# A change to a kernel

A Trainium2 kernel in raw Bass. Each change is traced through the code before it is run; then its result is given, and at the end why.

## The inputs

From the reference program:

~~~python
D_MODEL = 1024
BATCH = 1
SEQ = 256
DEPTH = 2
CTX_LEN = 256
GRID_W = 64
GLA_HEADS = 4
GLA_DK = 64
GLA_DV = 128
GLA_KW = GLA_HEADS * GLA_DK
GLA_VW = GLA_HEADS * GLA_DV
DECAY_RANK = 16
GATE_NORMALIZER = 16.0
CHUNK = 64
CONV_CH = D_MODEL - GLA_VW
CONV_K = 3
MIX_W = GLA_VW + CONV_CH
PROJ_SIZES = (GLA_KW, GLA_KW, GLA_VW, GLA_VW, DECAY_RANK, DECAY_RANK, CONV_CH, CONV_CH, CONV_CH)
PROJ_W = sum(PROJ_SIZES)
D_FF = 2816
N_EXPERTS = 8
TOP_K = 2
D_FF_EXPERT = 3584
N_DENSE = (DEPTH + 1) // 2
N_MOE = DEPTH // 2
EPS = 1e-6
kernel_name = "hybrid_gla_shortconv_moe_dit"
_drawn_inputs = setup_inputs
def setup_inputs(seed: int = 0) -> dict:
    key = jax.random.key(seed)
    ks = iter(jax.random.split(key, 32))
    nrm = lambda shape, scale: jax.random.normal(next(ks), shape, jnp.float32) * scale
    gain = lambda shape: 1.0 + nrm(shape, 0.02)
    d = D_MODEL
    return {
        "x": nrm((BATCH, SEQ, d), 1.0),
        "c": nrm((BATCH, d), 1.0),
        "ctx": nrm((BATCH, CTX_LEN, d), 1.0),
        "c_ctx": nrm((d,), 1.0),
        "w_mod": nrm((DEPTH, d, 6 * d), d ** -0.5),
        "b_mod": nrm((DEPTH, 6 * d), 0.02),
        "g_mix_pre": gain((DEPTH, d)),
        "g_mix_post": gain((DEPTH, d)),
        "w_in": nrm((DEPTH, d, PROJ_W), d ** -0.5),
        "w_decay": nrm((DEPTH, 2, DECAY_RANK, GLA_KW), DECAY_RANK ** -0.5),
        "b_decay": nrm((DEPTH, 2, GLA_KW), 0.5),
        "gla_norm": gain((DEPTH, GLA_DV)),
        "conv_w": nrm((DEPTH, CONV_K, CONV_CH), CONV_K ** -0.5),
        "w_out": nrm((DEPTH, MIX_W, d), MIX_W ** -0.5),
        "g_ffn_pre": gain((DEPTH, d)),
        "g_ffn_post": gain((DEPTH, d)),
        "w1": nrm((N_DENSE, d, D_FF), d ** -0.5),
        "w3": nrm((N_DENSE, d, D_FF), d ** -0.5),
        "w2": nrm((N_DENSE, D_FF, d), D_FF ** -0.5),
        "w_router": nrm((N_MOE, d, N_EXPERTS), d ** -0.5),
        "e_w1": nrm((N_MOE, N_EXPERTS, d, D_FF_EXPERT), d ** -0.5),
        "e_w3": nrm((N_MOE, N_EXPERTS, d, D_FF_EXPERT), d ** -0.5),
        "e_w2": nrm((N_MOE, N_EXPERTS, D_FF_EXPERT, d), D_FF_EXPERT ** -0.5),
    }
def setup_inputs(seed=0):
    import zlib
    import numpy as np
    out = dict(_drawn_inputs(seed))
    spreads = {}
    factors = {'gla_norm': 4.047}
    for name, (base, spread) in spreads.items():
        noise = np.random.default_rng([zlib.crc32(name.encode()), seed]).standard_normal(out[name].shape)
        drawn = base * np.exp(spread * noise) if base else spread * noise
        out[name] = __import__('jax').numpy.asarray(drawn.astype(out[name].dtype))
    for name, factor in factors.items():
        out[name] = (out[name] * factor).astype(out[name].dtype)
    return out
~~~

## The kernel

This version passes the check below. Parts that the changes do not touch are left out, as marked.

~~~python
from contextlib import ExitStack
from itertools import islice
import numpy as np
import concourse.bass as bass
from concourse import mybir
F32 = mybir.dt.float32
BF16 = mybir.dt.bfloat16
F32R = mybir.dt.float32r
I32 = mybir.dt.int32
U8 = mybir.dt.uint8
ALU = mybir.AluOpType
ACT = mybir.ActivationFunctionType
# ... lines 13 to 16 left out
KD = D // P
CTX, SEQ = 256, 256
TOK = CTX + SEQ
TT = SEQ // P
DEPTH = 2
HEADS, DK, DV = 4, 64, 128
RT = HEADS * DK // P
RANK = 16
CHUNK = 64
NCH = TOK // CHUNK
NG = TOK // P
GATE_NORM = 16.0
EPS = 1e-6
DFF = 2816
JF = DFF // P
NE = 8
DFE = 3584
JE = DFE // P
LEVELS = [32, 16, 8, 4, 2, 1]
COL = {"qk": 0, "v": 512, "g": 1024, "a": 1536, "B": 1568, "C": 2080, "h": 2592}
BM, GMP, GMO, GFP, GFO, BD, GN, CW, CC, CX = 0, 48, 56, 64, 72, 80, 84, 85, 97, 105
VROWS = 113
MODS = {"start": ((0, 0), (0, 1), (0, 2), (0, 3)), "keys": ((0, 4), (0, 5)), "added": ((0, 6), (0, 7)),
        "states": ((0, 8), (0, 9)), "outputs": ((0, 10), (0, 11), (1, 0)), "residual": ((1, 1), (1, 2)),
        "entry": ((1, 3),), "second": ((1, 4), (1, 5)), "entry1": ((1, 6),), "keys1": ((1, 7), (1, 8)),
        "states1": ((1, 9),), "last": ((1, 10), (1, 11))}
SLOTS = 4
CHUNKW = KD * 512
IN_AT = SLOTS * CHUNKW
HIGH_AT = IN_AT + KD * TOK
ROWS_AT = HIGH_AT + 3 * KD * P
RINGW = ROWS_AT + 1024
UNITS = 2 * JF
PAIRS = KD // 2
IN_UNITS = []
for L_ in range(DEPTH):
    IN_UNITS += [("qk", L_, p) for p in range(PAIRS)] + [("v", L_, p) for p in range(PAIRS)]
    IN_UNITS += [("g", L_, m) for m in range(4)] + [(w, L_, i) for i in range(4) for w in "ChB"]
    IN_UNITS += [("y", L_, m) for m in range(KD)]
PAIR_UNITS = [unit for unit in IN_UNITS if unit[0] in ("qk", "v") and unit[2] < PAIRS - 1]
IN_AT_UNIT = {unit: u for u, unit in enumerate(IN_UNITS)}
BLK = 512
# ... lines 59 to 65 stand in the diff
ROUNDS = [2 * KD // (4 // len(blocks)) for blocks in SPANS]
def gate_up(s):
    return [("gu", s, i) for i in range(ROUNDS[s])]
def downs(s):
    return [("dn", b, i) for b in SPANS[s] for i in range(2)]
ORDER = sum([gate_up(s) + (downs(s - 1) if s else []) for s in range(NS)], []) + downs(NS - 1)
PLACE = {piece: n for n, piece in enumerate(ORDER)}
PER = len(ORDER)
HIGHS = 3
STEPS = 2 * NB
SUMS = [(t, half) for half in range(2) for t in range(2)]
def big_step(b, t):
    blocks = SPANS[b // 2]
    return 4 * (b // 2) + t * len(blocks) + b % 2
gates_end = [("gu", s, ROUNDS[s] - 2) for s in range(NS)]
ups_end = [("gu", s, ROUNDS[s] - 1) for s in range(NS)]
turns_at = {("gu", s, ROUNDS[s] // 2 - 1): SPANS[s - 1] for s in range(1, NS)}
turns_at["dn", NB - 3, 1] = SPANS[NS - 1]
def lay_out(nc, eng, tag, count_of, few, few_end, mid, big, rest):
    root = nc.cur_bb
    chosen = count_of(eng, 0)
    eng.br_cond(chosen < FEW + 1, f"{tag}_few0", f"{tag}_wide0")
    nc.switch_bb(f"{tag}_wide0", parent=root)
    eng.br_cond(chosen < P + 1, f"{tag}_mid0", f"{tag}_big0")
    for e in range(NE):
        if e:
            nc.switch_bb(f"{tag}_to_mid{e}", parent=root)
            few_end(e - 1)
            eng.br(f"{tag}_mid{e}")
        nc.switch_bb(f"{tag}_mid{e}", parent=root)
        narrow_next = eng.mark_branch_hint_location() if e + 1 < NE else None
        mid(e)
        eng.br(f"{tag}_done{e}")
        done = nc.switch_bb(f"{tag}_done{e}", parent=root)
        if e + 1 < NE:
            chosen = count_of(eng, e + 1)
            eng.br_cond(chosen < FEW + 1, f"{tag}_few{e + 1}", f"{tag}_wide{e + 1}").branch_hint(narrow_next)
            wide = nc.switch_bb(f"{tag}_wide{e + 1}", parent=done)
            eng.br_cond(chosen < P + 1, f"{tag}_over{e + 1}", f"{tag}_big{e + 1}")
            nc.switch_bb(f"{tag}_over{e + 1}", parent=wide)
            eng.br(f"{tag}_mid{e + 1}")
# ... lines 107 to 134 left out
def plan():
# ... lines 136 to 142 left out
    def mods(place, banks=None):
        at = [0]
        def nxt():
            at[0] += 1
            return rot() if banks is None else banks[(at[0] - 1) % len(banks)]
        chunks = MODS[place]
        for n, ch in enumerate(chunks):
            use(("mrow", *ch), nxt(), ("mod", *ch))
            if n:
                use(("mcol", *chunks[n - 1]), nxt())
        use(("mcol", *chunks[-1]), nxt())
# ... lines 154 to 157 left out
    for n, ch in enumerate(start):
        use(("mrow", *ch), rot(), ("mod", *ch))
        if n:
            use(("mcol", *start[n - 1]), rot())
        if n == 2:
            use(("ssq", 0), 4)
    use(("mcol", *start[-1]), rot())
    for L in range(DEPTH):
# ... lines 166 to 237 left out
def hybrid_backbone(nc, x, c, ctx_in, c_ctx, w_mod, b_mod, g_mix_pre, g_mix_post, w_in, w_decay, b_decay, gla_norm,
# ... lines 239 to 260 left out
    for ch in chunk_order:
        i = min(range(SLOTS), key=lambda s: -1 if last_chunk[s] is None else chunk_last[last_chunk[s]])
# ... lines 263 to 266 left out
    with ExitStack() as stack:
# ... lines 268 to 275 left out
        ring, ring_r = sb_twice("ring", [P, RINGW])
        xT = sb("xT", [P, KD, TOK])
        hT, x_low = sb_twice("hT", [P, KD, TOK])
# ... lines 279 to 283 left out
        norms, norms_r = sb_twice("norms", [P, 6, TOK])
        sq, rs, tmp = norms[:, 0:2, :], norms[:, 2:4, :], norms[:, 4:6, :]
# ... lines 286 to 290 left out
        vecs = sb("vecs", [P, DEPTH, VROWS])
        modv = sb("modv", [P, DEPTH, 6, KD, 2])
# ... lines 293 to 303 left out
        def part(at, *dims, of=work):
            n = int(np.prod(dims))
            a = of[:, at:at + n]
# ... lines 307 to 309 left out
                a = a.rearrange("p (a b c) -> p a b c", a=dims[0], b=dims[1])
            if len(dims) == 4:
                a = a.rearrange("p (a b c d) -> p a b c d", a=dims[0], b=dims[1], c=dims[2])
            return a
        in_high = part(IN_AT, KD, TOK, of=ring_r)
        in_w_high = part(HIGH_AT, 3, KD * P, of=ring_r)
        mrow = ring[:, ROWS_AT:ROWS_AT + 512]
        wdec = ring[:, ROWS_AT + 512:ROWS_AT + 1024].rearrange("p (l n) -> p l n", l=DEPTH)
        qT = part(0, RT, TOK)
        kT = part(1024, RT, TOK)
        vtok = part(2048, NG, HEADS * DV)
        la = part(4096, 2, RT, TOK)
        kdt = part(4096, 2, NG, HEADS * DK)
        cum = part(6144, 2, RT, TOK)
        lvl = part(8192, 2, 2, RT, TOK)
        att = part(12288, 4, 4, P)
        a2 = work[:, 12288:12288 + 2 * TOK].rearrange("p (a b) -> p a b", a=2)
        states = hT[:, :, :].rearrange("p a b -> p (a b)").rearrange("p (d c r v) -> p d c r v", d=2, c=NCH, r=RT)
        ffh = part(0, JF, TOK)
        w_high = part(0, 3, KD, P, of=work_r)
        w2_parts = [part(at_, 3, 512, of=of) for of, at_ in ((ring_r, HIGH_AT), (ring_r, HIGH_AT + 1536), (work_r, 0),
                                                             (work_r, 1536))]
        w2_high, ff_high, ff_low = [[words[:, n, :] for words in w2_parts] for n in range(3)]
        def unit_high(u):
            return in_w_high[:, u - 3].rearrange("p (k n) -> p k n", k=KD) if 3 <= u < 6 else w_high[:, u % 3]
        htok = part(0, TT, D)
        xsel = part(2048, KD, P)
        xsel_high = part(0, KD, P, of=work_r)
        xsel_low = part(1024, KD, P, of=work_r)
        xsel2 = part(JF * TOK + 1024, KD, P)
        yslot = part(5120, 2, D)
        swt = part(7168, 2, SEQ)
        swt_up = part(7680, SEQ)
        swt2 = part(7936, SEQ)
        selg = part(8192, 2, TT, 256)
        selw = part(9216, 2, TT, 256)
        yacc = part(3072, TT, D)
        gate_diag, gate_rows = xT[:, :, 0:P], xT[:, :, P:2 * P]
        esg = part(10240, 2, BLK)
        slotno = part(13312, 256)
        before = part(13568, P)
# ... lines 351 to 363 stand in the diff
        xrow = mixT[:, :, :].rearrange("p a b -> p (a b)").rearrange("p (t d) -> p t d", t=NG)
        iota_i = work[:, 1024:1024 + P].bitcast(I32)
        iota_j = work[:, 1152:1152 + P].bitcast(I32)
        ixor = work[:, 1280:1280 + P].bitcast(I32)
        iota_t = work[:, 1408:1408 + TOK].bitcast(I32)
        iota_r = work[:, 1920:1921].bitcast(I32)
        itmp = work[:, 2048:2048 + P]
        iota_s = work[:, 12288:12288 + 256].bitcast(I32)
        iota_b = work[:, 12544:12544 + P].bitcast(I32)
        iota_e = work[:, 12672:12672 + NE * NE].bitcast(I32)
        osb = hT[:, :, :].rearrange("p a b -> p (a b)").rearrange("p (t d) -> p t d", t=NG)
        def slot(name, of=ring):
            i = slot_of[name]
            return of[:, i * CHUNKW:(i + 1) * CHUNKW]
        tile_ready = sem("tile_ready")
        mod_order = [name[1:] for name, _, _ in uses if name[0] == "mrow"]
        drained = [sem(f"bank{i}_drained") for i in range(8)]
        chunk_in = [sem(f"chunk_in{i}") for i in range(SLOTS)]
        rows_in = sem("rows_in")
        consts_in = [sem(f"consts_in{i}") for i in range(DEPTH)]
        router_in = sem("router_in")
        wdec_in = sem("wdec_in")
        vrow_clear = sem("vrow_clear")
        iota_done = sem("iota_done")
        consts_done = sem("consts_done")
        csil_ready = sem("csil_ready")
        sq_ready = sem("sq_ready")
        sq_used = sem("sq_used")
        rs_ready = sem("inverse_rms_ready")
        scaled = sem("scaled")
        mod_ready = sem("mod_ready")
        h_ready = sem("h_ready")
        high_row = sem("high_row")
        res_ready = sem("res_ready")
        lnz_ready = sem("lnz_ready")
        cum_ready = sem("cum_ready")
        diff_ready = sem("diff_ready")
        decay_ready = sem("decay_ready")
        level_ready = sem("level_ready")
        state_diff = sem("state_diff")
        state_exp = sem("state_exp")
# ... lines 405 to 422 left out
        sums_clear = sem("sums_clear")
        piece_in = [sem(f"piece_in{i}") for i in range(ESLOTS)]
        piece_free = [sem(f"piece_free{i}") for i in range(ESLOTS)]
# ... lines 426 to 479 left out
        def wait_tile(eng, name):
            eng.wait_ge(tile_ready, tile_at[name] + 1)
        def wait_drained(eng, name):
            eng.wait_ge(drained[bank_of[name]], nth_of[name] + 1)
        def drains(ins, name):
            ins.then_inc(drained[bank_of[name]], 1)
        def bank(name):
            return ps[bank_of[name]]
        def first_col(L):
            return 0 if L == 0 else CTX
        def unit_weights(u, of=ring):
            j = u // 2
            w = slot(("ff", j // 2), of).rearrange("p (w k n) -> p w k n", w=2, k=KD)
            return w[:, u % 2, :, (j % 2) * P:(j % 2 + 1) * P]
        def unit_tile(u):
            return ("ffu" if u % 2 else "ffg", u // 2)
        def in_chunk(u):
            kind, L, i = IN_UNITS[u]
            return ("wo", L, i // 4) if kind == "y" else (kind, L)
        def in_words(u, of=ring):
            kind, L, i = IN_UNITS[u]
            ch = in_chunk(u)
            w = slot(ch, of).rearrange("p (k n) -> p k n", k=KD)
            if kind in ("qk", "v"):
                return w[:, 2 * i:2 * i + 2, :]
            return w[:, :, (i % 4) * P:(i % 4 + 1) * P]
        def in_high_words(u):
            k, n = in_words(u).shape[1:]
            return in_w_high[:, u % 3, 0:k * n].rearrange("p (k n) -> p k n", k=k)
        def wait_used(eng, u):
            kind, L, i = IN_UNITS[u]
            if IN_UNITS[u] in PAIR_UNITS:
                eng.wait_ge(pair_used, PAIR_UNITS.index(IN_UNITS[u]) + 1)
            elif kind == "qk":
                wait_tile(eng, ("k", L, RT - 1))
            elif kind == "v":
                wait_tile(eng, ("v", L, NG - 1))
            else:
                wait_tile(eng, (kind, L, i))
        def wait_step_used(eng, d):
            if d % JF == JF - 1:
                wait_tile(eng, ("y2", 4 * (d // JF) + 3))
            else:
                eng.wait_ge(w2_used, d - d // JF + 1)
        def piece(e, key):
            at_ = e * PER + PLACE[key]
# ... lines 526 to 531 stand in the diff
            eng.wait_ge(piece_in[s], 16 * (turn_ + 1))
        free_count = [0] * ESLOTS
        freed_by = {}
        for e_ in range(NE):
            for key_ in ORDER:
                s_ = piece(e_, key_)[0]
                kind_, n_, i_ = key_
                if kind_ == "gu" and i_ == ROUNDS[n_] - 2:
                    freed_by[e_, key_] = (egate_ready, e_ * STEPS + 2 * SPANS[n_][-1] + 2)
                elif kind_ == "gu" and i_ == ROUNDS[n_] - 1:
                    freed_by[e_, key_] = (gu_ready, e_ * STEPS + 2 * SPANS[n_][-1] + 2)
                elif key_ == ("dn", NB - 1, 1):
                    freed_by[e_, key_] = (y_ready, STEPS * (e_ + 1))
                else:
                    free_count[s_] += 1
                    freed_by[e_, key_] = (piece_free[s_], free_count[s_])
        def frees(ins, e, key):
            if freed_by[e, key][0] is piece_free[piece(e, key)[0]]:
                ins.then_inc(piece_free[piece(e, key)[0]], 1)
        def wait_free(eng, at_):
            eng.wait_ge(*freed_by[at_ // PER, ORDER[at_ % PER]])
        def gate_bank(b):
            return ps[2 + b % 2]
        def up_bank(b):
            return ps[3] if len(SPANS[b // 2]) == 1 else ps[6 + b] if b < 2 else ps[4 + b % 2]
        def narrow_bank(b):
            return ps[(4 if b // 2 == 1 else 2) + b % 2]
        def rows(w, a, n):
            return w[:, a:a + n].rearrange("(k p) n -> p k n", p=P)
        def expert_rows(w, expert, r0, tiles, a, n):
            return w[0, expert, r0:r0 + tiles * P, a:a + n].rearrange("e (k p) n -> p (e k) n", p=P)
        def count_of(eng, e):
            if e == 0:
                return eng.value_load(cnt_i[0:1, 0:1], min_val=0, max_val=SEQ)
            if e == 1:
                eng.wait_ge(order_ready, 1)
            return eng.value_load(queue_i[0:1, 0, e:e + 1], min_val=0, max_val=SEQ)
        @block.sync
        def _(sp):
            for t in range(NG):
                src = ctx_in[0] if t < 2 else x[0]
                sp.dma_start(xrow[:, t, :], src[(t % 2) * P:(t % 2 + 1) * P, :]).then_inc(rows_in, 16)
            for ch in chunk_order:
                before_ = chunk_before[ch]
                if before_ is not None and before_[0] == "w2" and before_[2] < 2:
                    sp.wait_ge(w2_used, before_[1] * (JF - 1) + 8 * (before_[2] + 1))
                elif before_ is not None:
                    sp.wait_ge(tile_ready, chunk_last[before_] + 1)
                kind = ch[0]
                dst = slot(ch)
                full = chunk_in[slot_of[ch]]
                d3 = dst.rearrange("p (k n) -> p k n", k=KD)
                if kind == "mod":
                    sp.dma_start(d3, rows(w_mod[ch[1]], 512 * ch[2], 512)).then_inc(full, 16)
                elif kind == "a":
                    sp.dma_start(d3[:, :, 0:2 * RANK], rows(w_in[ch[1]], COL["a"], 2 * RANK)).then_inc(full, 16)
                elif kind in COL:
                    sp.dma_start(d3, rows(w_in[ch[1]], COL[kind], 512)).then_inc(full, 16)
                elif kind == "wo":
                    sp.dma_start(d3, rows(w_out[ch[1]], 512 * ch[2], 512)).then_inc(full, 16)
                elif kind == "ff":
                    d4 = dst.rearrange("p (w k n) -> p w k n", w=2, k=KD)
                    sp.dma_start(d4[:, 0], rows(w1[0], 256 * ch[1], 256)).then_inc(full, 16)
                    sp.dma_start(d4[:, 1], rows(w3[0], 256 * ch[1], 256)).then_inc(full, 16)
                else:
                    k0 = 8 * ch[2]
                    nk = min(8, JF - k0)
                    src = rows(w2[0][k0 * P:(k0 + nk) * P], 512 * ch[1], 512)
                    sp.dma_start(d3[:, 0:nk], src).then_inc(full, 16)
            for e in range(NE):
                expert = slice(0, 1)
                if e:
                    sp.wait_ge(order_ready, 1)
                    expert = bass.ds(sp.value_load(queue_i[0:1, 1, e:e + 1], min_val=0, max_val=NE - 1), 1)
                for key in ORDER:
                    s, turn_ = piece(e, key)
# ... lines 608 to 614 stand in the diff
                    kind, n, i = key
                    if kind == "gu":
                        tiles = 4 // len(SPANS[n])
                        width = PIECE // tiles
                        w = e_w3 if i % 2 else e_w1
                        src = expert_rows(w, expert, (i // 2) * tiles * P, tiles, 2 * BLK * n, width)
                        sp.dma_start(dst.rearrange("p (k n) -> p k n", k=tiles), src).then_inc(piece_in[s], 16)
                    else:
                        r0 = n * BLK + i * 2 * P
                        src = e_w2[0, expert, r0:r0 + 2 * P, :].rearrange("e (p k) n -> p (e k n)", k=2)
                        sp.dma_start(dst, src).then_inc(piece_in[s], 16)
            for i in range(4):
                wait_drained(sp, ("out", i))
                sp.dma_start(out[0, (i // 2) * P:(i // 2 + 1) * P, (i % 2) * 512:(i % 2 + 1) * 512],
                             osb[:, i // 2, (i % 2) * 512:(i % 2 + 1) * 512]).then_inc(stored, 16)
            sp.wait_ge(stored, 64)
        @block.gpsimd
        def _(pool):
            pool.memset(vrow, 0.0).then_inc(vrow_clear, 1)
            pool.iota(iota_i, pattern=[[1, P]], base=0, channel_multiplier=0).then_inc(iota_done, 1)
            pool.iota(iota_j, pattern=[[0, P]], base=0, channel_multiplier=1).then_inc(iota_done, 1)
            pool.iota(iota_t, pattern=[[0, NCH], [1, CHUNK]], base=0, channel_multiplier=0).then_inc(iota_done, 1)
            pool.iota(iota_r, pattern=[[1, 1]], base=0, channel_multiplier=1).then_inc(iota_done, 1)
            wait_drained(pool, ("y", DEPTH - 1, 0))
            pool.iota(iota_s, pattern=[[1, 256]], base=0, channel_multiplier=0).then_inc(iota2_done, 1)
            pool.iota(iota_b, pattern=[[1, P]], base=0, channel_multiplier=-1).then_inc(iota2_done, 1)
            pool.iota(iota_e, pattern=[[1, NE], [-1, NE]], base=0, channel_multiplier=0).then_inc(iota2_done, 1)
            pool.memset(yacc, 0.0).then_inc(sums_clear, 1)
            wait_drained(pool, ("y", DEPTH - 1, KD - 1))
            pool.memset(hid, 0.0).then_inc(sums_clear, 1)
        @block.tensor
        def _(pe):
            at = [0]
            def begin(name, ahead=0):
                assert tile_at[name] == at[0] + ahead, name
                if nth_of[name]:
                    pe.wait_ge(drained[bank_of[name]], nth_of[name])
                return bank(name)
            def end(ins):
                ins.then_inc(tile_ready, 1)
                at[0] += 1
            def weights(ch, **dims):
                pe.wait_ge(chunk_in[slot_of[ch]], chunk_value[ch])
                if not dims:
                    dims = {"k": KD}
                names = " ".join(dims)
                return slot(ch).rearrange(f"p ({names} n) -> p {names} n", **dims)
            nsq = [0]
            def add_square(name, k, tiles, n):
                if k == 0 and nth_of[name]:
                    pe.wait_ge(drained[bank_of[name]], nth_of[name])
                pe.wait_ge(sq_ready, nsq[0] + 1)
                ins = pe.matmul(bank(name)[:, 0:n], ones[:], sq[:, nsq[0] % 2, 0:n],
                                start=(k == 0), stop=(k == tiles - 1))
                if k < tiles - 1:
                    ins.then_inc(sq_used, 1)
                else:
                    assert tile_at[name] == at[0], name
                    end(ins)
                nsq[0] += 1
            def last_square(name, n):
                acc = begin(name)
                pe.wait_ge(sq_used, squares_used[name] + KD - 1)
                pe.matmul(acc[:, 0:n], ones[:], tmp[:, 0, 0:n], start=True, stop=False)
                nsq[0] += KD
                pe.wait_ge(sq_ready, nsq[0])
                end(pe.matmul(acc[:, 0:n], ones[:], sq[:, (nsq[0] - 1) % 2, 0:n], start=False, stop=True))
            def added_squares(name, added, n):
                pe.wait_ge(drained[bank_of[name]], nth_of[name])
                pe.wait_ge(sq_used, squares_used[name] + added)
                pe.matmul(bank(name)[:, 0:n], ones[:], tmp[:, 0, 0:n], start=True, stop=False)
                nsq[0] += added
                for k in range(added, KD):
                    add_square(name, k, KD, n)
            def square_sum(name, tiles, n):
# ... lines 690 to 700 left out
            def mod_cols(layer, i):
                acc = begin(("mcol", layer, i))
# ... lines 703 to 713 left out
            def in_unit(unit):
                u = IN_AT_UNIT[unit]
                pe.wait_ge(in_split, u + 1)
                return in_high_words(u), in_words(u, ring_r)
# ... lines 718 to 761 left out
            for L in range(DEPTH):
# ... lines 763 to 780 left out
                for x_ in (in_high, x_low):
                    for kk in range(2):
                        for g in range(4):
                            k = 4 * kk + g
                            ins = pe.matmul(acc[2 * RANK * g:2 * RANK * (g + 1), :], w[:, k, 0:2 * RANK],
                                            x_[:, k, :].bitcast(F32), start=(kk == 0 and x_ is in_high),
                                            stop=(kk == 1 and x_ is x_low), skip_group_check=True)
                end(ins)
                wait_drained(pe, ("a", L))
                pe.wait_ge(wdec_in, 16 * 4 * DEPTH)
# ... lines 791 to 917 left out
                if L == 0:
# ... lines 919 to 922 left out
                    for k in range(KD):
                        tiles = [(accs[u][:], 0, w_high[:, u, k, :], unit_weights(u, ring_r)[:, k, :]) for u in first]
                        row_products(KD + k, tiles, x_high[:, k, :], x_low[:, k, :], k == 0, k == KD - 1)
                    for u in range(len(first), UNITS):
                        acc = begin(unit_tile(u))
                        pe.wait_ge(w_split, u + 1)
                        high, low = unit_high(u), unit_weights(u, ring_r)
# ... lines 930 to 933 left out
                    for half in range(2):
# ... lines 935 to 939 left out
                        for i in range(3):
                            w = slot(("w2", half, i), ring_r).rearrange("p (k n) -> p k n", k=KD)
# ... lines 942 to 963 left out
            for k in range(KD):
                pe.wait_ge(h_ready, 3 * KD + k + 1)
                for t in range(TT):
                    ins = pe.matmul(acc[:, t * NE:(t + 1) * NE], hT[:, k, CTX + t * P:CTX + (t + 1) * P], wr[:, k, :],
                                    start=(k == 0 and t == 0), stop=(k == KD - 1), skip_group_check=True)
            end(ins)
            for i in range(4):
                acc = begin(("ht", i))
                for j in range(4):
                    k = 4 * (i % 2) + j
                    o = CTX + (i // 2) * P
                    ins = pe.transpose(acc[:, j * P:(j + 1) * P], hT[:, k, o:o + P], ident[:])
# ... lines 976 to 1018 left out
            def few(e):
# ... lines 1020 to 1023 left out
                def hidden(s, part_):
# ... lines 1025 to 1029 left out
                    for i in range(part_ * half, (part_ + 1) * half, 2):
# ... lines 1031 to 1033 left out
                        for kk in range(tiles):
                            k = (i // 2) * tiles + kk
                            for n, b in enumerate(blocks):
                                at_ = (kk * len(blocks) + n) * BLK
                                for w in range(2):
                                    ins = pe.matmul(narrow_bank(b)[H * w:H * w + H, :], x[:, k, 0:H],
                                                    piece_words(e, pair[w])[:, at_:at_ + BLK],
# ... lines 1041 to 1045 left out
                def turn(b):
# ... lines 1047 to 1049 left out
                    for q in range(2):
                        ins = pe.transpose(ps[6 + b % 2][:, q * P:(q + 1) * P],
                                           hid[:, b % 2, 0:2 * P].rearrange("p (c q) -> p q c", q=2)[:, q], ident[:])
                    ins.then_inc(turn_ready, 2)
                def down(b, parts=(0, 1)):
                    pe.wait_ge(eh_ready, e * STEPS + 2 * b + 2)
                    for i in parts:
                        key = ("dn", b, i)
                        wait_piece(pe, e, key)
                        for jj in range(2):
                            j = 2 * i + jj
                            for half in range(2):
                                o = jj * D + half * BLK
                                ins = pe.matmul(ps[0][H * half:H * half + H, :],
                                                eh[:, b % 2, ((j % 2) * 2 + j // 2) * H:][:, 0:H],
                                                piece_words(e, key)[:, o:o + BLK],
# ... lines 1066 to 1095 left out
            def mid(e):
                pe.sem_inc(extra_ready, 3)
                def piece_product(key, outs, high, low, first, last, parts=(range(4),)):
                    n = e * PER + PLACE[key]
                    w_high_ = highs[n % HIGHS]
                    w_low_ = piece_words(e, key, ring_r)
                    for part_ in parts:
                        pe.wait_ge(high_ready, n + 1)
                        for q in part_:
                            cols = slice(q * BLK, (q + 1) * BLK)
# ... lines 1106 to 1109 left out
                        if part_ is parts[-1]:
                            ins.then_inc(high_used, 1)
                        pe.wait_ge(low_ready, n + 1)
                        for q in part_:
                            ins = pe.matmul(outs[q], high[q], w_low_[:, q * BLK:(q + 1) * BLK], start=False,
# ... lines 1115 to 1136 left out
                def turn(b):
# ... lines 1138 to 1140 left out
                    for j in range(4):
                        ins = pe.transpose(ps[6 + b % 2][:, j * P:(j + 1) * P], every_second(hid[:, b % 2, :], j),
                                           ident[:])
                    ins.then_inc(turn_ready, 2)
                def down(b):
                    pe.wait_ge(eh_ready, e * STEPS + 2 * b + 2)
                    pe.wait_ge(eh_low_ready, e * STEPS + 2 * b + 2)
                    for i in range(2):
                        js = [2 * i + q // 2 for q in range(4)]
                        ins = piece_product(("dn", b, i), [ps[q % 2][:] for q in range(4)],
                                            [eh_high[:, b % 2, j * P:(j + 1) * P] for j in js],
                                            [eh_low[:, b % 2, j * P:(j + 1) * P] for j in js],
# ... lines 1153 to 1178 left out
            def big(e):
# ... lines 1180 to 1197 left out
                def down(s):
                    for b in SPANS[s]:
                        for t in range(2):
# ... lines 1201 to 1203 left out
                            for i in range(2):
                                key = ("dn", b, i)
                                wait_piece(pe, e, key)
                                for jj in range(2):
                                    j = 2 * i + jj
                                    for half in range(2):
                                        o = jj * D + half * BLK
                                        ins = pe.matmul(ps[half][:], big_eh[:, 2 * t + b % 2, j * P:(j + 1) * P],
                                                        piece_words(e, key)[:, o:o + BLK],
# ... lines 1213 to 1216 left out
                def turn(s):
                    for t in range(2):
                        for b in SPANS[s]:
                            pe.wait_ge(hid_ready, e * STEPS + big_step(b, t) + 1)
                            pe.wait_ge(eh_ready, e * STEPS + big_step(b, t))
                            for j in range(4):
                                ins = pe.transpose(ps[6 + b % 2][:, j * P:(j + 1) * P],
                                                   every_second(big_hid[:, 2 * t + b % 2, :], j), ident[:])
                            ins.then_inc(turn_ready, 1)
                for s in range(NS):
                    nb = len(SPANS[s])
                    tiles = 4 // nb
                    for t in range(2):
# ... lines 1230 to 1232 left out
                        for i in range(ROUNDS[s]):
                            key = ("gu", s, i)
                            wait_piece(pe, e, key)
                            for q in range(4):
                                k = (i // 2) * tiles + q // nb
                                acc = ps[2 + 2 * (i % 2) + q % nb]
                                ins = pe.matmul(acc[:], x[:, k, :], piece_words(e, key)[:, q * BLK:(q + 1) * BLK],
# ... lines 1240 to 1269 left out
        def _(act):
# ... lines 1271 to 1294 left out
            def square(src, n):
# ... lines 1296 to 1298 left out
                act.activation(sq[:, i % 2, 0:n], src, ACT.Square).then_inc(sq_ready, 1)
# ... lines 1300 to 1312 left out
            def modulate(norm, layer, s, c0, high=None):
                scale, shift = modv[:, layer, s + 1], modv[:, layer, s]
                halves = [(1, slice(CTX, TOK))] if c0 else [(0, slice(0, CTX)), (1, slice(CTX, TOK))]
                for k in range(KD):
# ... lines 1317 to 1319 left out
                    if high is not None:
                        for w, cols in halves:
                            ins = act.activation(high[:, k, cols], hT[:, k, cols], ACT.Identity,
                                                 scale=scale[:, k, w:w + 1], bias=shift[:, k, w:w + 1])
                        ins.then_inc(high_row, 1)
                    for w, cols in halves:
                        ins = act.activation(hT[:, k, cols], hT[:, k, cols], ACT.Identity,
# ... lines 1327 to 1334 left out
            def gated(name, m, layer, s, c0):
                gate = modv[:, layer, s, m]
                src = bank(name)
                if c0 == 0:
                    act.activation(hT[:, m, 0:CTX], src[:, 0:CTX], ACT.Identity, scale=gate[:, 0:1])
                drains(act.activation(hT[:, m, CTX:], src[:, CTX - c0:TOK - c0], ACT.Identity, scale=gate[:, 1:2]), name)
# ... lines 1341 to 1349 left out
            def take_rows(*chunks):
                for layer, i in chunks:
                    wait_tile(act, ("mrow", layer, i))
                    if (layer, i) != (0, 0):
                        wait_tile(act, ("mcol", *mod_order[mod_order.index((layer, i)) - 1]))
# ... lines 1355 to 1367 left out
            for L in range(DEPTH):
# ... lines 1369 to 1378 left out
                if L == 0:
                    for layer in range(DEPTH):
# ... lines 1381 to 1503 left out
            def few(e):
# ... lines 1505 to 1507 left out
                for blocks in SPANS:
# ... lines 1509 to 1513 left out
                    for b in blocks:
                        act.wait_ge(turn_ready, e * STEPS + 2 * b + 2)
                        act.copy(eh[:, b % 2, 0:256], ps[6 + b % 2][:, 0:256]).then_inc(eh_ready, 2)
# ... lines 1517 to 1519 left out
            def mid(e):
# ... lines 1521 to 1533 left out
                def turned(b):
                    act.wait_ge(turn_ready, e * STEPS + 2 * b + 2)
                    act.copy(eh_high[:, b % 2, :], ps[6 + b % 2][:]).then_inc(eh_ready, 2)
# ... lines 1537 to 1549 left out
            def big(e):
                act.sem_inc(high_ready, PER)
                take_gather(e, xsel)
                for blocks in SPANS:
# ... lines 1554 to 1559 left out
                    for t in range(2):
                        for b in blocks:
                            act.wait_ge(turn_ready, e * STEPS + big_step(b, t) + 1)
                            act.copy(big_eh[:, 2 * t + b % 2, :], ps[6 + b % 2][:]).then_inc(eh_ready, 1)
# ... lines 1564 to 1578 left out
        def _(dve):
# ... lines 1580 to 1585 left out
            def wait_step(n=None):
                dve.wait_ge(vstep, steps[0] if n is None else n)
# ... lines 1588 to 1620 left out
            def split_unit(u):
# ... lines 1622 to 1629 left out
                low_part(unit_weights(u, ring_r), unit_weights(u), unit_high(u).bitcast(F32)).then_inc(w_split, 1)
            def split_step(d):
# ... lines 1632 to 1634 left out
                w_low = slot(ch, ring_r).rearrange("p (k n) -> p k n", k=KD)[:, k % 8, :]
# ... lines 1636 to 1647 left out
            def split_in(*units):
                for unit in units:
# ... lines 1650 to 1656 left out
                    low_part(in_words(u, ring_r), in_words(u), in_high_words(u).bitcast(F32)).then_inc(in_split, 1)
            def output_low(*tiles):
                for m in tiles:
                    u = IN_AT_UNIT["y", 1, m]
                    dve.wait_ge(y1_high, m + 1)
                    low_part(in_words(u, ring_r), in_words(u), in_high_words(u).bitcast(F32)).then_inc(in_split, 1)
# ... lines 1663 to 1666 left out
            def low_row(norm, k, low, high):
                dve.wait_ge(h_ready, KD * norm + k + 1)
                low_part(low[:, k, :], hT[:, k, :], high[:, k, :].bitcast(F32)).then_inc(x_split, 1)
# ... lines 1670 to 1675 left out
            def normalise(norm, c0, split=None, between=()):
                r = inverse(TOK - c0)
                for k in range(KD):
                    divide(hT[:, k, c0:], xT[:, k, c0:], r)
# ... lines 1680 to 1686 left out
            def add_branch(post, names, c0):
                r = inverse(TOK - c0)
                def scale(k):
                    wait_drained(dve, names(k))
                    divide(hT[:, k, c0:], hT[:, k, c0:], r)
                scale(0)
                for k in range(KD):
# ... lines 1694 to 1696 left out
                    dve.tensor_tensor(xT[:, k, c0:], xT[:, k, c0:], hT[:, k, c0:], ALU.add).then_inc(res_ready, 1)
            def add_one_square(name, k, n):
# ... lines 1699 to 1701 left out
                if k == 0:
                    ins = dve.tensor_copy(acc, sq[:, i % 2, 0:n])
                else:
                    dve.wait_ge(sq_used, squares_used[name] + k)
                    ins = dve.tensor_tensor(acc, acc, sq[:, i % 2, 0:n], ALU.add)
# ... lines 1707 to 1711 left out
            def take_mods(*chunks):
                for layer, i in chunks:
                    name = ("mcol", layer, i)
# ... lines 1715 to 1724 left out
                    if gain is None:
# ... lines 1726 to 1737 left out
            for k in range(3):
                divide(hT[:, k, :], xT[:, k, :], r)
            take_mods(*MODS["start"][2:4])
            for p in range(PAIRS):
                split_in(("qk", 0, p))
                for k in (2 * p, 2 * p + 1):
                    low_row(0, k, x_low, in_high)
                    if k + 3 < KD:
                        divide(hT[:, k + 3, :], xT[:, k + 3, :], r)
            split_in(("v", 0, 0), ("v", 0, 1))
            for L in range(DEPTH):
# ... lines 1749 to 1865 left out
                for d in range(2):
                    order = list(range(NCH)) if d == 0 else list(range(3, -1, -1)) + list(range(NCH - 1, 3, -1))
                    seen = set()
                    for at_, ch in enumerate(order):
# ... lines 1870 to 1877 left out
                        for r in range(RT):
                            add = acc[:, (2 * j + r) * DV:(2 * j + r + 1) * DV]
                            if nxt is None:
# ... lines 1881 to 1940 left out
                if L:
                    dve.wait_ge(mod_ready, 12 * DEPTH)
# ... lines 1943 to 1973 left out
            lg = small[:, 12:14, :]
            drains(dve.tensor_copy(lg, bank(("lg",))[:, 0:TT * NE].rearrange("p (t e) -> p t e", t=TT)), ("lg",))
            wait_drained(dve, ("lg",))
            top = small[:, 11, 0:TT]
            step(dve.tensor_reduce(top, lg, AX_X, ALU.max))
            wait_step()
            dve.tensor_scalar(small[:, 2, :], lg[:, 0, :], top[:, 0:1], None, ALU.subtract).then_inc(logits_in, 1)
            dve.tensor_scalar(small[:, 3, :], lg[:, 1, :], top[:, 1:2], None, ALU.subtract).then_inc(logits_in, 1)
            sel = small[:, 0:2, :]
            mine = lg.unsqueeze(3).broadcast_to([P, TT, NE, NE])
            other = lg.unsqueeze(2).broadcast_to([P, TT, NE, NE])
            tie4 = tie.rearrange("p (e j) -> p e j", e=NE).unsqueeze(1).broadcast_to([P, TT, NE, NE])
            larger = rank_words[:, 0].rearrange("p t (e j) -> p t e j", e=NE)
            equal = rank_words[:, 1].rearrange("p t (e j) -> p t e j", e=NE)
            step(dve.tensor_tensor(larger, other, mine, ALU.is_gt))
            step(dve.tensor_tensor(equal, other, mine, ALU.is_equal))
            wait_step()
            step(dve.tensor_tensor(equal, equal, tie4, ALU.mult))
            wait_step()
            step(dve.tensor_tensor(larger, larger, equal, ALU.add))
            wait_step()
            step(dve.tensor_reduce(small[:, 8:10, :], larger, AX_X, ALU.add))
            wait_step()
            dve.tensor_scalar(sel, small[:, 8:10, :], 1.5, None, ALU.is_lt).then_inc(sel_counted, 1)
            dve.wait_ge(sel_counted, 1)
            share = small[:, 6:8, :]
            dve.wait_ge(ex_ready, 1)
            step(dve.tensor_tensor(share, small[:, 4:6, :], sel, ALU.mult))
            wait_step()
            total = small[:, 11, 2:2 + TT]
            step(dve.tensor_reduce(total, share, AX_X, ALU.add))
            wait_step()
            step(dve.reciprocal(total, total))
            wait_step()
            for t in range(TT):
                step(dve.tensor_scalar(share[:, t, :], share[:, t, :], total[:, t:t + 1], None, ALU.mult))
            place = small[:, 8:10, :]
            wait_tile(dve, ("pos",))
            acc = bank(("pos",))
            step(dve.scalar_tensor_tensor(out=place, in0=acc[:, 0:TT * NE].rearrange("p (t e) -> p t e", t=TT),
                                          scalar=1.0, in1=sel, op0=ALU.add, op1=ALU.mult))
            drains(dve.tensor_copy(cnt_i[:], acc[:, 2 * NE:3 * NE]), ("pos",))
            wait_step()
            step(dve.tensor_scalar(place, place, 1.0, None, ALU.subtract))
            wait_step()
            dve.wait_ge(sums_clear, 2)
            wait_drained(dve, ("pos",))
            dve.tensor_copy(small[:, 14, 2:3], ones[:, 0:1]).then_inc(route_ready, 1)
            def select(e):
                if e >= 2:
                    dve.wait_ge(sum_done, 4 * (e - 1))
                for t in range(TT):
                    one_hot = (small[:, 2:4, :] if e else place)[:, t, e:e + 1]
                    part_of = (small[:, 4:6, :] if e else share)[:, t, e:e + 1]
                    dve.tensor_scalar(selg[:, e % 2, t, :], slotno, one_hot, None,
                                      ALU.is_equal).then_inc(sel_ready, 1)
                    dve.tensor_scalar(selw[:, e % 2, t, :], slotno, one_hot, part_of,
                                      ALU.is_equal, ALU.mult).then_inc(sel_ready, 1)
            def arrange():
                R = NE - 1
                counts, ids = small[:, 10, :], slotno[:, 0:NE]
                rank, up, spot = small[:, 15, 1:NE], small[:, 12, 1:NE], small[:, 13, 1:NE]
                words = yslot[:, 0, 0:7 * R * R].rearrange("p (k a b) -> p k a b", k=7, a=R)
                more, same, here = words[:, 0], words[:, 1], words[:, 2]
                def by_row(a):
                    return a.unsqueeze(2).broadcast_to([P, R, R])
                def by_column(a):
                    return a.unsqueeze(1).broadcast_to([P, R, R])
                step(dve.tensor_copy(counts, cnt_i[:]))
                wait_step()
                step(dve.tensor_tensor(more, by_row(counts[:, 1:NE]), by_column(counts[:, 1:NE]), ALU.is_gt))
                step(dve.tensor_tensor(same, by_row(counts[:, 1:NE]), by_column(counts[:, 1:NE]), ALU.is_equal))
                wait_step()
                step(dve.tensor_tensor(same, same, tie.rearrange("p (e j) -> p e j", e=NE)[:, 1:NE, 1:NE], ALU.mult))
                wait_step()
                step(dve.tensor_tensor(more, more, same, ALU.add))
                wait_step()
                step(dve.tensor_reduce(rank, more, AX_X, ALU.add))
                wait_step()
                step(dve.tensor_scalar(up, rank, 2.0, 1.0, ALU.mult, ALU.add))
                step(dve.tensor_scalar(spot, rank, -2.0, float(2 * R), ALU.mult, ALU.add))
                wait_step()
                step(dve.tensor_tensor(spot, spot, up, ALU.min))
                wait_step()
                step(dve.tensor_tensor(here, by_row(ids[:, 1:NE]), by_column(spot), ALU.is_equal))
                wait_step()
                taken = [(counts[:, 1:NE], small[:, 12, 1:NE]), (ids[:, 1:NE], small[:, 13, 1:NE])]
                taken += [(place[:, t, 1:NE], small[:, 2 + t, 1:NE]) for t in range(TT)]
                taken += [(share[:, t, 1:NE], small[:, 4 + t, 1:NE]) for t in range(TT)]
                for k, (src, _) in enumerate(taken):
                    step(dve.tensor_tensor(words[:, (0, 1, 3, 4, 5, 6)[k]], here,
# ... lines 2065 to 2086 left out
            def few(e):
# ... lines 2088 to 2094 left out
                for b in range(NB):
# ... lines 2096 to 2098 left out
                    for q in range(2):
                        cols = slice(q * 256, (q + 1) * 256)
                        dve.tensor_tensor(hid[H * q:H * q + H, b % 2, 0:256], esg[H:2 * H, b % 2, cols],
# ... lines 2102 to 2112 left out
            def mid(e):
                dve.sem_inc(extra_done, 3)
                def split(n):
                    if n < PER:
                        at_ = e * PER + n
                        dve.wait_ge(high_ready, at_ + 1)
                        low_part(piece_words(e, ORDER[n], ring_r), piece_words(e, ORDER[n]),
                                 highs[at_ % HIGHS].bitcast(F32)).then_inc(low_ready, 1)
                def gate(b):
# ... lines 2122 to 2125 left out
                    dve.tensor_tensor(hid[:, b % 2, :], esg[:, b % 2, :], up_bank(b)[:],
                                      ALU.mult).then_inc(hid_ready, 2)
                def turned(b):
                    dve.wait_ge(eh_ready, e * STEPS + 2 * b + 2)
                    low_part(eh_low[:, b % 2, :], ps[6 + b % 2][:],
                             eh_high[:, b % 2, :].bitcast(F32)).then_inc(eh_low_ready, 2)
# ... lines 2132 to 2152 left out
            def big(e):
# ... lines 2154 to 2177 left out
                for s, blocks in enumerate(SPANS):
                    for t in range(2):
                        for b in blocks:
# ... lines 2181 to 2184 left out
                            dve.tensor_tensor(big_hid[:, 2 * t + b % 2, :], esg[:, b % 2, :], up[:],
# ... lines 2186 to 2238 left out
~~~

## The check

Each version is built for the chip and then run in the instruction-level simulator with its race detector on. The run must end, and the outputs must be finite and agree with the reference within bounds. A version can fail by a data race, a semaphore race, a deadlock, NaN or inf, wrong values, a read of memory that it has not written, or a refusal by the build. The simulator fills memory that was never written with NaN and refuses most reads of bytes that still belong to an earlier tile.

## Change 1, to the kernel above

~~~diff
--- before.py
+++ after.py
@@ -59,7 +59,7 @@
 NB = DFE // BLK
 PIECES = 6
 PIECE = 4 * BLK
-ESLOTS = RINGW // PIECE
+ESLOTS = RINGW // PIECE + 1
 FEW = 64
 SPANS = [[b for b in (2 * s, 2 * s + 1) if b < NB] for s in range((NB + 1) // 2)]
 NS = len(SPANS)
@@ -351,13 +351,14 @@
         tie = part(13696, NE * NE)
         rank_words = part(13760, 2, TT, NE * NE)
         spare_words = mixT[:, :, :].rearrange("p a b -> p (a b)")
-        hid = spare_words[:, 0:2 * BLK].rearrange("p (a n) -> p a n", a=2)
-        eh = spare_words[:, 2 * BLK:4 * BLK].rearrange("p (a n) -> p a n", a=2)
-        big_hid = spare_words[:, 0:4 * BLK].rearrange("p (a n) -> p a n", a=4)
-        big_eh = spare_words[:, 4 * BLK:8 * BLK].rearrange("p (a n) -> p a n", a=4)
+        hid = sq
+        eh = spare_words[:, PIECE:PIECE + 2 * BLK].rearrange("p (a n) -> p a n", a=2)
+        big_words = hT[:, :, :].rearrange("p a b -> p (a b)")
+        big_hid = big_words[:, 0:4 * BLK].rearrange("p (a n) -> p a n", a=4)
+        big_eh = big_words[:, 4 * BLK:8 * BLK].rearrange("p (a n) -> p a n", a=4)
         rounded_words = x_high[:, :, :].rearrange("p a b -> p (a b)")
-        eh_high = rounded_words[:, 2 * BLK:4 * BLK].rearrange("p (a n) -> p a n", a=2)
-        eh_low = rounded_words[:, 4 * BLK:6 * BLK].rearrange("p (a n) -> p a n", a=2)
+        eh_high = rounded_words[:, PIECE:PIECE + 2 * BLK].rearrange("p (a n) -> p a n", a=2)
+        eh_low = rounded_words[:, PIECE + 2 * BLK:PIECE + 4 * BLK].rearrange("p (a n) -> p a n", a=2)
         highs = [x_low[:, 0:4, :].rearrange("p a b -> p (a b)"), x_low[:, 4:8, :].rearrange("p a b -> p (a b)"),
                  norms_r[:, 2:6, :].rearrange("p a b -> p (a b)")]
         vrow = part(13824, DEPTH, P)
@@ -526,6 +527,8 @@
             return at_ % ESLOTS, at_ // ESLOTS
         def piece_words(e, key, of=ring):
             s = piece(e, key)[0]
+            if s == ESLOTS - 1:
+                return (rounded_words if of is ring_r else spare_words)[:, 0:PIECE]
             return of[:, s * PIECE:(s + 1) * PIECE]
         def wait_piece(eng, e, key):
             s, turn_ = piece(e, key)
@@ -608,7 +611,7 @@
                     if turn_ == 0 and s < 2 * SLOTS:
                         sp.wait_ge(tile_ready, chunk_last[last_chunk[s // 2]] + 1)
                     elif turn_ == 0:
-                        wait_tile(sp, ("mcol", 1, 11) if s == ESLOTS - 1 else ("y", 1, KD - 1))
+                        wait_tile(sp, ("mcol", 1, 11) if s == ESLOTS - 2 else ("y", 1, KD - 1))
                     else:
                         wait_free(sp, e * PER + PLACE[key] - ESLOTS)
                     dst = piece_words(e, key)
~~~

### Trace

1. The hunks, in order.
   - `ESLOTS` gains one: the piece slot count, and the lengths of `piece_in` and `piece_free`.
   - `hid` moves from `spare_words[:, 0:1024]` to `sq`. `eh` moves to `spare_words` 2048:3072. `big_hid` and `big_eh` move to `hT` words 0:2048 and 2048:4096. `eh_high` and `eh_low` move to `rounded_words` 2048:3072 and 3072:4096.
   - `piece_words` sends the last slot to words 0:2048 of `spare_words`, or of `rounded_words` for the float32r view.
   - The first-turn wait on `("mcol", 1, 11)` now goes with `ESLOTS - 2`.

2. Slot arithmetic. `CHUNKW` = 8·512 = 4096, `IN_AT` = 16384, `HIGH_AT` = 16384 + 4096 = 20480, `ROWS_AT` = 20480 + 3072 = 23552, `RINGW` = 24576. With `PIECE` = 2048 there were 12 slots, and there are now 13. Slot 11 covers ring words 22528 to 24575, which contains `mrow` at 23552, so `ESLOTS - 2` = 11 keeps the `mcol` wait on the right slot. Slots 0 to 7 wait on chunk users, and 8, 9, 10 and 12 wait on `("y", 1, 7)`. No slot lost its wait.

3. Does slot 12 collide inside its new home? `spare_words` is flattened `mixT`, and `xrow`, viewed with 4 rows of 1024, shows 4096 words. Slot 12 takes 0:2048, `eh` and `eh_high` 2048:3072, `eh_low` 3072:4096. These are disjoint apart from `eh` and `eh_high`, which belong to different branches and shared their words before as well. The allocation line of `x_high` is left out, so its aliasing with `mixT` cannot be checked from the print.

4. Is slot 12 first filled too early? `wait_tile(sp, ("y", 1, KD - 1))` makes SP hold until PE completes the last output projection of layer 1. The Trainium skill (TensorE) states that matmuls complete in program order, so every earlier projection read is finished too. The initial `xrow` use is long past. No later printed code reads words 0:2048 of `mixT` other than through slot 12.

5. Piece turns by hand. `SPANS` = [[0,1],[2,3],[4,5],[6]], `ROUNDS` = 8, 8, 8, 4, so `PER` = 28 + 14 = 42. Piece 0 has slot 0 turn 0, piece 12 slot 12 turn 0, piece 13 slot 0 turn 1, which waits for piece 0 through `wait_free(at - 13)`. Piece 335, the last, is 335 = 25·13 + 10, slot 10 turn 25, waiting on `16 * 26`. `freed_by` and `frees` both derive from `piece`, so counts follow the new modulus. The refill distance grew by one, which only loosens SP's need, so no cycle appears. Two extra semaphores are small against the 256 on the core, of which some are reserved, though the full number is not printed.

6. `hid = sq`: shape and neighbours. `sq` is `norms[:, 0:2, :]`, shape [P, 2, 512], matching `hid[:, b % 2, :]` with 512 words. `highs[2]` is `norms_r[:, 2:6]`, disjoint. During the experts `sq` is idle by the printed lines: the squares belong to norms before and after. The question is who writes `hid` outside the experts.

7. The Pool block writes it:
   `wait_drained(pool, ("y", DEPTH - 1, KD - 1))`
   `pool.memset(hid, 0.0).then_inc(sums_clear, 1)`.
   Under the old layout this zeroed `mixT` words, dead once y(1,7) was done. Under the new one it zeroes all 1024 words of `sq`. Its only gates are the y(1,7) drain and the earlier Pool work.

8. Does anything use `sq` after the y(1,7) drain? The drain comes on ACT, in `gated`: `drains(act.activation(hT[:, m, CTX:], ...), name)`. The mix branch then has `add_branch`, which divides `hT`, adds it into `xT` and increments `res_ready`. The pre-FFN norm of layer 1 follows, since the router waits for `h_ready` beyond 3·KD and reads `hT` made by that norm. Its root mean square comes from `act.activation(sq[:, i % 2, 0:n], src, ACT.Square).then_inc(sq_ready, 1)`, which writes `sq[:, 0 or 1, 0:256]` for eight rows, and PE reads `sq` in `add_square`. The last of these squares is of the residual row that includes y(1,7), so it necessarily comes after the same drain that releases Pool.

9. Is the memset ordered against them by another edge? `sums_clear` is waited at 2 by DVE just before `route_ready`, after router logits, softmax and `pos`. That is after the pre-FFN norm finished. The printed uses of `sq_ready` and `sq_used` pass between ACT, PE and DVE; Pool neither waits on them nor signals them before the norm. ACT's printed `square` lines hide some waits (1296 to 1298), but the only Pool signal for this memset is `sums_clear`, incremented to 2 by it. Could a hidden ACT wait on `sums_clear` at 2 close it? Nothing printed indicates one, and the unchanged code had no need, as the memset touched another buffer.

10. Could Pool happen to finish first? Pool's wait fires at the ACT drain, and the memset covers 1024 words per partition. After the drain ACT and DVE continue with the branch norm and then eight new squares. Finishing first would be timing, not order. The reverse order is also unprotected; whether squares of y rows still sitting in `sq` for PE may be zeroed rests on left-out lines. The Trainium skill (overview) says that engines are independent and that unsynchronised access to one memory is a real hazard. So a write of `sq` by Pool, and writes by ACT and reads by PE, are unordered, outside any data-dependent branch.

11. The big-branch buffers. `big_words` is `hT`, whose 4096 words are also `x_low`, the home of `highs[0]` and `highs[1]`. A mid expert next to a big one could put a rounded piece over `big_hid` or `big_eh`. It needs a count above 128, while 256 tokens with two choices over eight experts average 64, and the handover waits are left out. Inside one big expert, the `hT` words were last read by the `("ht", i)` transposes, before the gathers. This remains secondary.

12. Operand legality: `hid` and `eh` remain fp32 SBUF operands; PE transposes from SBUF `hid` and DVE writes it. The Pool memset targets SBUF, which is allowed. No build refusal is visible.

13. Weighing. Slot 12 and its turns hold. The memset of `hid`, now `sq`, after only the y(1,7) drain conflicts with the layer 1 squares on every run. Zeroed squares could also spoil a norm, but the race detector should report the unordered pair first. The forecast is a data race.

Verdict before the run: it fails with a data race (chance of passing: 8 in 100).

### Result

The version failed with a data race.

~~~text
RaceCondition: Single-core race (core 0)
WRITE(norms) without proper synchronization with prior op WRITE(norms) which is Pool instruction #15, but this WRITE is only synchronized with Pool instructions through #10.
Prior Instruction I-1673 :  PL Memset wait:S[bank1_drained]>=44 out=[dt.float32@norms_set:[[3072, 128], [1, 1024]]] mode=Const constant=0  update:S[sums_clear]++1
Current Instruction I-20102 : ACT Activation wait:S[sq_used]>=42 out=[dt.float32@norms_set:[[3072, 128], [1, 256]]] in=[dt.float32@xT_set+256:[[4096, 128], [1, 256]], 0, 1, 0] func=ActivationFunctionType.Square  update:S[sq_ready]++1
~~~

## Trying a fix

Steps 7 to 9 found it: Pool instruction #15, released by `bank1_drained` at 44, clears `sq`, while the ACT Square knows Pool only through #10. The clear must follow the last norm's squares; the `("lg",)` drain lies after them and before DVE's `sums_clear` wait.

~~~diff
--- before.py
+++ after.py
@@ -644,5 +644,5 @@
             pool.iota(iota_e, pattern=[[1, NE], [-1, NE]], base=0, channel_multiplier=0).then_inc(iota2_done, 1)
             pool.memset(yacc, 0.0).then_inc(sums_clear, 1)
-            wait_drained(pool, ("y", DEPTH - 1, KD - 1))
+            wait_drained(pool, ("lg",))
             pool.memset(hid, 0.0).then_inc(sums_clear, 1)
         @block.tensor
~~~

The logits need all `h_ready` rows of the last pre-FFN norm, hence its finished square sums, so their drain orders Pool after the ACT writes and the PE and DVE reads of `sq`. DVE drains `("lg",)` before it waits for `sums_clear` at 2, so no cycle forms, and expert writes of `hid` still follow the clear. The remaining risk is a hidden conflict in slot 12 or in `big_words`, whose handovers are partly left out. Chance of passing: 77 in 100.

The patched version passed the check.

The patched version passed, so the reported pair is ordered; it was not run on a chip. The patch cures the fault and keeps the change, giving up overlap of the clear with the last pre-FFN norm. That this norm's sums end before the logits partly rests on left-out lines. "the last norm's squares" is loose: layer 1's pre-FFN squares are meant. "must follow" is too strict: a wait that put these squares after the clear would order the reported pair too. `h_ready` at `3 * KD + 1` would be an earlier gate, not run.

## Why change 1 failed

The deciding rule comes from the message: a write must be ordered after the prior write of the same bytes. The Trainium skill's overview agrees that engines run in parallel and order only through semaphores.

On a chip a late memset could zero squares before they are summed and spoil a norm; harm is possible, and how often is not run.

In the kernel before the change, `hid` lay in `spare_words`, away from `sq`.

The trace in hindsight. The forecast was right. Steps 6 to 10 decided it, and the message settles the doubt of step 9 about a hidden ACT wait: none ordered that Square after the memset.

Step 10's "squares of y rows still sitting in `sq`" being zeroed rests on omitted lines and stays open. Step 3's `x_high` allocation and step 11's handover waits are omitted as well. The patched version keeps slot 12 and the `hT` placement of `big_hid` and `big_eh` questioned in step 11, and passed the simulator; which expert branches that run took is not printed, so the pass does not settle step 11, and the chip is unproved.

To carry over. When a buffer name is moved onto storage that is still in use, check every unedited instruction that uses the name, above all an early clear on another engine, and whether its wait and signal order it against the new home's users.
